# A change to a kernel

A Trainium2 kernel in Tile. Each change is traced through the code before it is run; then its result is given, and at the end why.

## The inputs

From the reference program:

~~~python
D_MODEL = 1024
BATCH = 1
SEQ = 256
DEPTH = 2
HEAD_DIM = 64
N_HEADS_DIL = D_MODEL // 128
N_HEADS_FOX = D_MODEL // 128
BRANCH_W = N_HEADS_DIL * HEAD_DIM
D_SSM = BRANCH_W
SSM_GROUP = 16
N_SSM_GROUPS = D_SSM // SSM_GROUP
SSM_STATE = 64
DT_MIN = 1e-3
DT_MAX = 1e-1
DIL_PATTERNS = ((128, 1), (512, 4), (2048, 16))
ROPE_THETA = 500000.0
ROPE_DIM = HEAD_DIM // 4
Q_BLOCK = 128
N_MEM = 256
N_HEADS_X = 4
HEAD_DIM_X = D_MODEL // N_HEADS_X
D_FF = 2816
N_EXPERTS = 8
TOP_K = 2
D_FF_EXPERT = 1408
N_DENSE = (DEPTH + 1) // 2
N_MOE = DEPTH // 2
N_BRANCH = 3
DEEPNORM_ALPHA = (2 * DEPTH) ** 0.25
DEEPNORM_BETA = (8 * DEPTH) ** -0.25
LN_EPS = 1e-5
IN_SPLITS = (D_SSM, 3 * BRANCH_W, 3 * BRANCH_W, N_HEADS_FOX, N_BRANCH * D_MODEL)
N_IN = sum(IN_SPLITS)
kernel_name = "hybrid_s5_dilated_fox_moe_deepnorm"
F32 = jnp.float32
~~~

The reference program's inputs, by name, type and shape:

~~~text
x: float32 [1, 256, 1024]
mem: float32 [1, 256, 1024]
positions: int32 [1, 256]
w_in: float32 [2, 1024, 6664]
b_forget: float32 [2, 8]
ssm_lambda_re: float32 [2, 32, 64]
ssm_lambda_im: float32 [2, 32, 64]
ssm_log_dt: float32 [2, 32]
ssm_b_re: float32 [2, 32, 64, 16]
ssm_b_im: float32 [2, 32, 64, 16]
ssm_c_re: float32 [2, 32, 16, 64]
ssm_c_im: float32 [2, 32, 16, 64]
ssm_d: float32 [2, 512]
w_glu: float32 [2, 512, 512]
w_branch: float32 [2, 3, 512, 1024]
w_mix_out: float32 [2, 1024, 1024]
ln_mix_g: float32 [2, 1024]
ln_mix_b: float32 [2, 1024]
w_xq: float32 [2, 1024, 1024]
w_xk: float32 [2, 1024, 1024]
w_xv: float32 [2, 1024, 1024]
w_xo: float32 [2, 1024, 1024]
ln_x_g: float32 [2, 1024]
ln_x_b: float32 [2, 1024]
ffn_w_gate: float32 [1, 1024, 2816]
ffn_w_up: float32 [1, 1024, 2816]
ffn_w_down: float32 [1, 2816, 1024]
moe_w_router: float32 [1, 1024, 8]
moe_b_router: float32 [1, 8]
moe_w_gate: float32 [1, 8, 1024, 1408]
moe_w_up: float32 [1, 8, 1024, 1408]
moe_w_down: float32 [1, 8, 1408, 1024]
ln_ffn_g: float32 [2, 1024]
ln_ffn_b: float32 [2, 1024]
~~~

## The kernel

This version passes the check below. Parts that the changes do not touch are left out, as marked.

~~~python
import math
import concourse.bass as bass
import concourse.tile as tile
from concourse import mybir
from concourse.masks import make_identity
F32 = mybir.dt.float32
F32R = mybir.dt.float32r
I32 = mybir.dt.int32
U32 = mybir.dt.uint32
AF = mybir.ActivationFunctionType
ALU = mybir.AluOpType
AX = mybir.AxisListType
PSUM = bass.MemoryType.PSUM
P = 128
D = 1024
KT = 8
S = 256
NT = 2
# ... lines 19 to 22 left out
NPIECE = 16
# ... lines 24 to 43 left out
class Trunk:
# ... lines 45 to 62 left out
    def after(self, units, fn):
        self.later.append([units, fn])
# ... lines 65 to 76 left out
        for _ in gen:
            pass
    def run(self):
# ... lines 80 to 84 left out
            tc.tile_pool(name="slot", bufs=18) as self.slots,
            tc.tile_pool(name="mm", bufs=3, space=PSUM) as self.mm,
            tc.tile_pool(name="aux", bufs=5, space=PSUM) as self.aux,
        ):
            self.make_plan()
            self.ident = self.const.tile([P, P], F32, name="ident")
# ... lines 91 to 102 left out
    def slot(self, shape, dt=F32, name="slot"):
        return self.slots.tile(shape, dt, name=name, tag="slot")
    def bank(self, pool, name="bank"):
        return pool.tile([P, 512], F32, name=name, tag=pool.name)
    def work(self, shape, name, dt=F32):
        return self.small.tile(shape, dt, name=name, tag="work", bufs=8)
    def sm(self, shape, name, dt=F32, bufs=2):
        return self.small.tile(shape, dt, name=name, tag=name, bufs=bufs)
    def make_plan(self):
        a = self.a
        def ws(w, k, c0, c1):
# ... lines 114 to 128 left out
        for l in range(DEPTH):
# ... lines 130 to 132 left out
            ws(w, 8, OFF_U, OFF_U + BW)
            if l == 0:
                ws(a["w_xk"][0], 8, 0, D)
            ws(w, 8, OFF_FOX, OFF_FOX + 2 * BW)
            xs(w, OFF_DIL, OFF_DIL + 3 * BW)
            for n in (2, 1):
                ws(w, 8, OFF_G + n * D, OFF_G + (n + 1) * D)
                ws(wb[n], 4, 0, D)
            ws(w, 8, OFF_G, OFF_G + BW)
            ws(a["w_glu"][l], 4, 0, BW)
            ws(w, 8, OFF_G + BW, OFF_G + D)
            ws(wb[0], 4, 0, D)
            down(a["w_mix_out"][l], KT)
            xs(a["w_xv"][l], 0, 512)
            ws(a["w_xq"][l], 8, 0, D)
            xs(a["w_xv"][l], 512, D)
            down(a["w_xo"][l], KT)
            if l == 0:
                ws(a["w_xk"][1], 8, 0, D)
            if l % 2 == 0:
                for c in range(0, DFF, 256):
                    ws(a["ffn_w_gate"][l // 2], 8, c, c + 256)
                    ws(a["ffn_w_up"][l // 2], 8, c, c + 256)
# ... lines 156 to 162 left out
    def load_raw(self, item):
        src, k, n = item
        t = self.slot([P, k, n], name="raw")
        self.nc.sync.dma_start(t, src)
        return t
    def prefetch(self, end):
        while self.issued < min(len(self.plan), end):
# ... lines 170 to 175 left out
    def split(self, raw, keep=False):
        k, n = raw.shape[1], raw.shape[2]
        if keep:
            t = self.slot([P, 2, k, n], F32R, name="split")
        else:
            t = self.splits.tile([P, 2, k, n], F32R, name="split", tag="split")
        self.nc.scalar.copy(t[:, 0], raw)
        self.nc.vector.tensor_sub(t[:, 1], raw, t[:, 0].bitcast(F32))
        return t[:, 0], t[:, 1]
    def parts(self, dst, ps, scale=1.0):
        self.nc.scalar.mul(dst[0], ps, scale)
        hi = dst[0].bitcast(F32)
        if scale == 1.0:
            self.nc.vector.tensor_sub(dst[1], ps, hi)
        else:
            self.nc.vector.scalar_tensor_tensor(dst[1], ps, scale, hi, op0=ALU.mult, op1=ALU.subtract)
    def mm3(self, ps, left, right, first, last):
        (lh, ll), (rh, rl) = left, right
        mm = self.nc.tensor.matmul
        mm(ps, lh, rh, start=first, stop=False)
        mm(ps, lh, rl, start=False, stop=False)
        mm(ps, ll, rh, start=False, stop=last)
    def gemm_ws(self, chunks, k, mov, evac):
        w = 1024 // k
        pair = 0
        for _ in range(chunks):
            raw = self.next_raw()
            n = raw.shape[2]
            ps = None
            for c in range(0, n, w):
                wh, wl = self.split(raw[:, :, c:c + w])
                for j in range(0, w, P):
                    f = (c + j) // P
                    if f % 2 == 0:
                        ps = self.bank(self.mm).rearrange("p (a b) -> p a b", a=2)
# ... lines 211 to 217 left out
    def gemm_xs(self, groups, stat, evac, mid=None):
        for g in range(groups):
            ps, held = None, []
            for half in range(2):
                raw = self.next_raw()
                n = raw.shape[2]
                if ps is None:
                    ps = [self.bank(self.mm)[:, :n] for _ in range(NT)]
                def one(t, k, parts):
                    for j in range(2):
                        s = slice(t * P, t * P + P)
                        self.mm3(ps[t], (stat[0][:, k + j, s], stat[1][:, k + j, s]),
                                 (parts[0][:, j], parts[1][:, j]), k + j == 0, k + j == KT - 1)
                for c in range(0, 4, 2):
                    parts = self.split(raw[:, c:c + 2])
                    k = half * 4 + c
                    if mid:
                        held.append((k, parts))
# ... lines 236 to 247 left out
    def banks4(self, name):
        b = [self.bank(self.mm, name) for _ in range(3)] + [self.bank(self.aux, name)]
        return [b[0:2], b[2:4]]
    def gemm_down(self, k, stat, last=3):
        ps = self.banks4("down")
        def one(t, n, kk, parts):
            s = slice(n * 512, n * 512 + 512)
            self.mm3(ps[t][n], stat(kk, t), (parts[0][:, 0, s], parts[1][:, 0, s]), kk == 0, kk == k - 1)
        tail = []
        for i in range(0, k, 2):
            raw = self.next_raw()
            for j in range(raw.shape[1]):
                parts = self.split(raw[:, j:j + 1], k - last <= i + j < k - 3)
                if i + j >= k - last:
                    tail.append((i + j, parts))
# ... lines 263 to 273 left out
    def make_constants(self):
# ... lines 275 to 279 left out
        df = self.slot([P, 4, 384], F32, name="distf")
        nc.vector.tensor_copy(df[:, 0], d)
        nc.vector.tensor_scalar(self.causal, df[:, 0], 0.0, NEG, op0=ALU.is_lt, op1=ALU.mult)
        self.tri = c.tile([P, S], F32, name="tri")
        nc.gpsimd.memset(self.tri, 1.0)
        nc.gpsimd.affine_select(self.tri, self.tri, pattern=[[1, S]], compare_op=ALU.is_ge, fill=0.0,
# ... lines 286 to 288 left out
        pf = c.tile([P, 2], F32, name="pf")
        nc.vector.tensor_copy(pf[:, 0:1], pi[:, 0:1])
        self.fsel = fs = c.tile([32, 5], F32, name="fsel")
        for b in range(1, 4):
            nc.vector.tensor_scalar(fs[:, b:b + 1], pf[:32, 0:1], 8.0 * b, None, op0=ALU.is_ge)
        nc.vector.tensor_scalar(fs[:, 0:1], fs[:, 1:2], -1.0, 1.0, op0=ALU.mult, op1=ALU.add)
        for b in range(1, 3):
            nc.vector.tensor_sub(fs[:, b:b + 1], fs[:, b:b + 1], fs[:, b + 1:b + 2])
        nc.vector.tensor_scalar_mul(fs[:, 4:5], fs[:, 0:1], -1.0)
        self.fwt = fw = c.tile([32, 6], F32, name="fwt")
        nc.vector.tensor_copy(fw[:, 0:2], fs[:, 2:4])
        nc.vector.tensor_add(fw[:, 2:3], fs[:, 0:1], fs[:, 1:2])
        nc.vector.tensor_scalar_mul(fw[:, 3:5], fs[:, 0:2], -1.0)
        nc.vector.tensor_add(fw[:, 5:6], fs[:, 2:3], fs[:, 3:4])
        fi = c.tile([32, 2, 8], I32, name="fi")
        nc.gpsimd.iota(fi[:, 0], pattern=[[-1, 8]], base=16, channel_multiplier=1)
        nc.vector.tensor_single_scalar(fi[:, 1], fi[:, 0], 7, op=ALU.bitwise_and)
        self.fmask = c.tile([32, 8], F32, name="fmask")
        nc.vector.tensor_copy(self.fmask, fi[:, 1])
        nc.vector.tensor_scalar(self.fmask, self.fmask, 0.0, None, op0=ALU.is_equal)
        self.neghalf = c.tile([P, 1], F32, name="neghalf")
        nc.gpsimd.memset(self.neghalf, -0.5)
        self.bforget = c.tile([P, DEPTH, NH], F32, name="bforget")
        src = self.a["b_forget"]
        nc.sync.dma_start(self.bforget, bass.AP(tensor=src.tensor, offset=src.offset,
                                                ap=[[0, P], [1, DEPTH * NH]]))
        yield
        nc.vector.tensor_single_scalar(pi[:, 1:2], pi[:, 0:1], 16, op=ALU.bitwise_and)
        nc.vector.tensor_copy(pf[:, 1:2], pi[:, 1:2])
        self.gmask = c.tile([P, 4], F32, name="gmask")
# ... lines 319 to 324 stand in the diff
            nc.vector.tensor_single_scalar(di, d, m, op=ALU.bitwise_and)
            nc.vector.tensor_copy(df[:, 2], di)
            nc.vector.scalar_tensor_tensor(df[:, 1], df[:, 2], 0.0, df[:, 1],
                                           op0=ALU.is_equal, op1=ALU.add)
        yield
        self.dilbias = c.tile([P, 384], F32, name="dilbias")
        nc.vector.tensor_scalar(df[:, 2], df[:, 1], 0.0, NEG, op0=ALU.is_equal, op1=ALU.mult)
        for m in (2.0, 3.0):
            nc.vector.tensor_scalar(df[:, 3], df[:, 1], m, math.log(m), op0=ALU.is_equal, op1=ALU.mult)
            nc.vector.tensor_add(df[:, 2], df[:, 2], df[:, 3])
        nc.vector.tensor_add(self.dilbias, df[:, 2], self.causal)
        self.rope_tables()
    def sincos(self, ang, sin, cosm1, w):
        nc = self.nc
        nc.vector.tensor_scalar(w, ang, 1.0 / (2 * math.pi), MAGIC, op0=ALU.mult, op1=ALU.add)
        nc.vector.tensor_scalar_add(w, w, -MAGIC)
        for part in (TWO_PI_HI, TWO_PI_MID, TWO_PI_LO):
            nc.vector.scalar_tensor_tensor(ang, w, -part, ang, op0=ALU.mult, op1=ALU.add)
        nc.vector.tensor_scalar(ang, ang, PI_SAFE, -PI_SAFE, op0=ALU.min, op1=ALU.max)
        nc.scalar.activation(sin, ang, AF.Sin)
        nc.scalar.activation(w, ang, AF.Sin, scale=0.5)
        nc.vector.scalar_tensor_tensor(cosm1, w, -2.0, w, op0=ALU.mult, op1=ALU.mult)
# ... lines 347 to 366 left out
    def to_features(self, src, t, dst):
        nc = self.nc
        for h in range(2):
            ps = self.bank(self.aux, "tp").rearrange("p (a b) -> p a b", a=4)
            for i in range(4):
                k = 4 * h + i
                nc.tensor.transpose(ps[:, i], src[:, k * P:(k + 1) * P], self.ident)
            self.parts([m[:, 4 * h:4 * h + 4, t * P:t * P + P] for m in dst], ps)
    def x_features(self, t):
        if t == 0:
            self.xt = self.new_features("xt")
        self.to_features(self.x[:, t], t, self.xt)
    def new_features(self, name):
        return (self.slot([P, KT, S], F32R, name=name + "h"), self.slot([P, KT, S], F32R, name=name + "l"))
    def load_x(self):
        self.x = self.slot([P, NT, D], name="x")
        src = self.a["x"].rearrange("o (t p) d -> p (o t) d", p=P)
        for t in range(NT):
            for h in range(2):
                s = slice(h * 512, h * 512 + 512)
                self.nc.sync.dma_start(self.x[:, t, s], src[:, t, s])
            self.prefetch(t + 1)
    def load_gb(self, g, b):
        gb = self.slot([P, 2, D], name="gb")
        for i, src in enumerate((g, b)):
            self.nc.sync.dma_start(gb[:, i], bass.AP(tensor=src.tensor, offset=src.offset,
                                                     ap=[[0, P], [1, D]]))
        return gb
    def residual(self, ps, t):
        for n in range(2):
            s = slice(n * 512, n * 512 + 512)
            self.nc.vector.scalar_tensor_tensor(self.x[:, t, s], self.x[:, t, s], ALPHA, ps[n],
                                                op0=ALU.mult, op1=ALU.add)
    def normalize(self, t, gb):
        nc = self.nc
        x = self.x[:, t]
        st = self.sm([P, 2, 6], "lnst")
        for n in range(2):
            nc.vector.bn_stats(st[:, n], x[:, n * 512:n * 512 + 512])
        mv = self.sm([P, 2], "lnmv")
        nc.vector.bn_aggr(mv, st.rearrange("p a b -> p (a b)"))
        rs = self.sm([P, 2], "lnrs")
        nc.vector.tensor_scalar_add(rs[:, 0:1], mv[:, 1:2], LN_EPS)
        nc.gpsimd.tensor_tensor(rs[:, 1:2], rs[:, 0:1], self.neghalf, op=ALU.pow)
        for n in range(2):
            s = slice(n * 512, n * 512 + 512)
            nc.vector.scalar_tensor_tensor(x[:, s], x[:, s], mv[:, 0:1], gb[:, 0, s],
                                           op0=ALU.subtract, op1=ALU.mult)
            nc.vector.scalar_tensor_tensor(x[:, s], x[:, s], rs[:, 1:2], gb[:, 1, s],
                                           op0=ALU.mult, op1=ALU.add)
    def add_norm(self, ps, gb, t):
        self.residual(ps[t], t)
        self.normalize(t, gb)
    def ssm_params(self):
        nc, c, a = self.nc, self.const, self.a
        n = DEPTH * NPIECE
        rows = self.work([n, 3, P], "lamrows")
        nc.sync.dma_start(rows[:, 0], a["ssm_lambda_re"].rearrange("l (i g) s -> (l i) (g s)", g=2))
        nc.sync.dma_start(rows[:, 1], a["ssm_lambda_im"].rearrange("l (i g) s -> (l i) (g s)", g=2))
        ldt = self.sm([n, 2], "ldt", bufs=1)
        nc.sync.dma_start(ldt, a["ssm_log_dt"].rearrange("l (i g) -> (l i) g", g=2))
        drow = self.work([DEPTH * 4, P], "drow")
        nc.sync.dma_start(drow, a["ssm_d"].rearrange("l (k p) -> (l k) p", p=P))
        nc.vector.tensor_copy(rows[:, 2].rearrange("p (g s) -> p g s", g=2),
                              ldt[:, :, None].to_broadcast([n, 2, 64]))
        yield
        ps = self.bank(self.aux, "lam")
        for j in range(3):
            nc.tensor.transpose(ps[:, j * n:(j + 1) * n], rows[:, j], self.ident[:n, :n])
        nc.tensor.transpose(ps[:, 3 * n:3 * n + 8], drow, self.ident[:8, :8])
        lam = self.work([P, 16, n], "lamw")
        nc.vector.tensor_copy(lam[:, 0:3].rearrange("p a b -> p (a b)"), ps[:, :3 * n])
# ... lines 439 to 466 stand in the diff
        nc.vector.reciprocal(den, den)
        yield
        self.quo = c.tile([P, 2, n], F32, name="quo")
        nc.vector.tensor_mul(t1, nr, lre)
        nc.vector.tensor_mul(t2, ni, lim)
        nc.vector.tensor_add(t1, t1, t2)
        nc.vector.tensor_mul(self.quo[:, 0], t1, den)
        nc.vector.tensor_mul(t1, ni, lre)
# ... lines 475 to 621 stand in the diff
        self.gelup = gp = self.slot([P, 2, 4, S], F32R, name="gelup")
        y = uy[:, 1]
        for k in range(0, 4, 2):
            ks = slice(k, k + 2)
            nc.vector.tensor_mul(w[:, 0, ks], y[:, ks], y[:, ks])
            nc.vector.tensor_scalar(w[:, 0, ks], w[:, 0, ks], 0.044715, 1.0, op0=ALU.mult, op1=ALU.add)
            nc.vector.tensor_mul(w[:, 0, ks], w[:, 0, ks], y[:, ks])
            nc.scalar.activation(w[:, 1, ks], w[:, 0, ks], AF.Tanh, scale=GELU_C)
            nc.vector.scalar_tensor_tensor(w[:, 0, ks], w[:, 1, ks], 1.0, y[:, ks], op0=ALU.add, op1=ALU.mult)
            nc.scalar.mul(gp[:, 0, ks], w[:, 0, ks], 0.5)
            nc.vector.scalar_tensor_tensor(gp[:, 1, ks], w[:, 0, ks], 0.5, gp[:, 0, ks].bitcast(F32),
                                           op0=ALU.mult, op1=ALU.subtract)
            yield
    def few_weights(self, src):
        nc = self.nc
        w = self.sm([P, KT, 8], "wfew", bufs=1)
        nc.sync.dma_start(w, src.rearrange("(k p) n -> p k n", p=P))
        wp = self.slot([P, 2, KT, 16, 8], F32R, name="wfewp")
        wide = w[:, :, None, :].to_broadcast([P, KT, 16, 8])
        nc.scalar.copy(wp[:, 0], wide)
        nc.vector.tensor_sub(wp[:, 1], wide, wp[:, 0].bitcast(F32))
        return wp.rearrange("p a k r n -> p a k (r n)")
    def few_outputs(self, wp, s):
        ps = self.bank(self.aux, "few")[:, :s.stop - s.start]
# ... lines 646 to 649 left out
        self.nc.scalar.copy(z, ps[:8])
        return z
    def forget_bias(self, l):
        nc = self.nc
        wp = self.few_weights(self.a["w_in"][l][:, OFF_F:OFF_F + NH])
        yield
        zt = self.few_outputs(wp, slice(0, S))
        yield
        ps = self.bank(self.aux, "flog")
        for t in range(NT):
            nc.tensor.transpose(ps[:, t * NH:(t + 1) * NH], zt[:, t * P:(t + 1) * P], self.ident[:8, :8])
        w = self.sm([P, 6, NT, NH], "fw", bufs=1)
        z, e, u, d, lg, m = (w[:, j] for j in range(6))
        nc.vector.tensor_add(z, ps[:, :NT * NH].rearrange("p (t h) -> p t h", t=NT),
                             self.bforget[:, l][:, None, :].to_broadcast([P, NT, NH]))
        nc.vector.scalar_tensor_tensor(e, z, -1.0, z, op0=ALU.mult, op1=ALU.min)
        nc.scalar.activation(e, e, AF.Exp)
# ... lines 667 to 675 left out
        lf = self.sm([P, NT, 4, NH], "lf", bufs=1)
        for j in range(4):
            nc.vector.scalar_tensor_tensor(lf[:, :, j], z, 0.0, lg, op0=ALU.min, op1=ALU.subtract)
        yield
        yield
        pc = self.bank(self.aux, "fcum")[:32, :S]
        nc.tensor.matmul(pc, lf[:, 0].rearrange("p j h -> p (j h)"), self.tri, start=True, stop=False)
        nc.tensor.matmul(pc[:, P:S], lf[:, 1].rearrange("p j h -> p (j h)"), self.tri[:, :P],
# ... lines 684 to 686 left out
        nc.scalar.copy(ch, pc)
        nc.vector.tensor_sub(cl, pc, ch.bitcast(F32))
        fq = self.sm([32, S], "fq", bufs=1)
        fk = self.sm([32, S], "fk", F32R, bufs=1)
        for i, dst in ((0, fq), (3, fk)):
            w = self.work([32, S], "fcw")
            nc.vector.tensor_scalar(w, ch.bitcast(F32), self.fwt[:, i:i + 1], self.fwt[:, i + 2:i + 3],
                                    op0=ALU.mult, op1=ALU.add)
            nc.vector.scalar_tensor_tensor(dst, cl, self.fwt[:, i + 1:i + 2], w, op0=ALU.mult, op1=ALU.add)
        self.forget = (fq, fk)
        yield
    def heads(self, qk, v, yt, bias, forget=False):
        nc = self.nc
        spans = ((0, slice(0, P)), (1, slice(P, 384)))
        st, py = {}, {}
        def weights(h):
            hp, j = h // 2, h % 2
            r = slice(64 * j, 64 * j + 64)
            q, k = qk[r, 0, hp], qk[r, 1, hp]
            ps = self.bank(self.aux, "sc")
            if forget:
                fq = self.work([32, S], "fqh", F32R)
                nc.gpsimd.tensor_scalar(fq, self.forget[0], self.fmask[:, h:h + 1], None, op0=ALU.mult)
            for t, cs in spans:
                ts = slice(t * P, t * P + P)
                nk = P * (t + 1)
                nc.tensor.matmul(ps[:, cs], q[:, ts], k[:, :nk], start=True, stop=not forget,
                                 tile_position=(r.start, 0))
                if forget:
                    nc.tensor.matmul(ps[:, cs], fq[:, ts], self.forget[1][:, :nk], start=False, stop=True)
            p = self.work([P, 512], "p")
            mx = self.sm([P, 6], "mx", bufs=4)
            for t, cs in spans:
                nc.vector.tensor_tensor_reduce(p[:, cs], ps[:, cs], bias[:, cs], -1.0, 3e38, op0=ALU.add,
                                               op1=ALU.min, accum_out=mx[:, t:t + 1])
            for t, cs in spans:
                nc.scalar.activation(p[:, cs], p[:, cs], AF.Exp, bias=mx[:, t:t + 1], scale=-1.0,
                                     accum_out=mx[:, 2 + t:3 + t])
            nc.vector.reciprocal(mx[:, 4:6], mx[:, 2:4])
            for t, cs in spans:
                nc.scalar.mul(p[:, cs], p[:, cs], mx[:, 4 + t:5 + t])
            return p
        def turn(p):
            pt = self.bank(self.aux, "pt")
            for c in range(3):
                nc.tensor.transpose(pt[:, c * P:(c + 1) * P], p[:, c * P:(c + 1) * P], self.ident)
            pts = self.work([P, 512], "pts")
            nc.scalar.copy(pts[:, :384], pt[:, :384])
            return pts
        def values(h, pts):
            hp, j = h // 2, h % 2
            r = slice(64 * j, 64 * j + 64)
            if j == 0:
                py[hp] = self.bank(self.aux, "py")
            o = py[hp]
            vs = slice(h * HD, (h + 1) * HD)
            nc.tensor.matmul(o[r, :S], v[:, 0, vs], pts[:, :S], start=True, stop=False,
                             tile_position=(0, r.start))
            nc.tensor.matmul(o[r, P:S], v[:, 1, vs], pts[:, S:384], start=False, stop=True,
                             tile_position=(0, r.start))
            if j == 1:
                nc.scalar.copy(yt[:, 0, hp], o[:, :S])
                nc.vector.tensor_sub(yt[:, 1, hp], o[:, :S], yt[:, 0, hp].bitcast(F32))
        for i in range(NH + 3):
# ... lines 751 to 756 left out
            yield
    def rope(self, dq, t):
        nc = self.nc
        v = dq[:, t].rearrange("p (h e) -> p h e", e=HD)
        x1, x2 = v[:, :, :8], v[:, :, 8:16]
        cc = self.rcos[:, t][:, None, :].to_broadcast([P, 16, 8])
        ss = self.rsin[:, t][:, None, :].to_broadcast([P, 16, 8])
        w = self.work([P, 4, 16, 8], "rope")
        nc.vector.tensor_mul(w[:, 0], x1, cc)
        nc.vector.tensor_mul(w[:, 1], x2, ss)
        nc.vector.tensor_mul(w[:, 2], x2, cc)
        nc.vector.tensor_mul(w[:, 3], x1, ss)
        nc.vector.tensor_sub(x1, w[:, 0], w[:, 1])
        nc.vector.tensor_add(x2, w[:, 2], w[:, 3])
    def dil_features(self, dq, dqk, j, h):
        nc = self.nc
        ps = self.bank(self.aux, "dqt").rearrange("p (a b) -> p a b", a=2)
        for i in range(2):
            c = j * BW + (2 * h + i) * P
            for t in range(NT):
                nc.tensor.transpose(ps[:, i, t * P:(t + 1) * P], dq[:, t, c:c + P], self.ident)
        if j == 0:
            nc.scalar.mul(dqk[:, 0, 2 * h:2 * h + 2], ps, HD ** -0.5)
        else:
            nc.scalar.copy(dqk[:, 1, 2 * h:2 * h + 2], ps)
    def branch(self, n, yt, gate):
        nc = self.nc
        def evac(pair, ps):
            fs = slice(2 * pair, 2 * pair + 2)
            if n == 2:
                nc.vector.scalar_tensor_tensor(self.merged[:, fs], gate[:, fs], 1.0, ps, op0=ALU.add, op1=ALU.mult)
                return
            w = self.work([P, 2, S], "brw")
            nc.vector.scalar_tensor_tensor(w, gate[:, fs], 1.0, ps, op0=ALU.add, op1=ALU.mult)
            nc.vector.tensor_add(self.merged[:, fs], self.merged[:, fs], w)
            if n == 0:
                mh, ml = self.mergedp
                nc.scalar.mul(mh[:, fs], self.merged[:, fs], 0.5)
                nc.vector.scalar_tensor_tensor(ml[:, fs], self.merged[:, fs], 0.5, mh[:, fs].bitcast(F32),
                                               op0=ALU.mult, op1=ALU.subtract)
        self.gemm_ws(2, 4, (yt[:, 0], yt[:, 1]), evac)
    def gates(self, gate, first, chunks):
        self.gemm_ws(chunks, 8, self.xt, lambda j, ps: self.nc.scalar.activation(
            gate[:, 2 * (first + j):2 * (first + j) + 2], ps, AF.Tanh, scale=0.5))
    def mixer(self, l):
        nc = self.nc
        def ssm_all():
            if l == 0:
                yield from self.ssm_params()
                yield from self.ssm_layer_params(0)
            yield from self.ssm_steps(l)
        self.x_features(0)
        vv = self.slot([P, 2, NT, BW], name="vv")
        if l == 0:
            ssm = self.side(ssm_all(), .5)
        self.gemm_xs(1, self.xt, lambda g, t, ps: nc.scalar.copy(vv[:, 0, t], ps),
                     mid=lambda: self.x_features(1))
        if l == 0:
            self.load_mem()
            for t in range(NT):
                self.after(2 + t, lambda t=t: self.to_features(self.mem[:, t], t, self.mt))
        self.uy = self.slot([P, 2, 4, S], name="uy")
        if l == 1:
            fb = self.side(self.forget_bias(l), 1)
        self.gemm_ws(2, 8, self.xt, lambda j, ps: nc.scalar.copy(self.uy[:, 0, 2 * j:2 * j + 2], ps))
# ... lines 822 to 824 left out
        if l == 1:
            ssm = self.side(ssm_all(), 0.6)
        else:
            self.rate(ssm, .9)
        if l == 0:
            self.kt = self.cross_keys()
        fqk = self.slot([P, 2, 4, S], name="fqk")
        def evac_fqk(j, ps):
            if j < 2:
                nc.scalar.mul(fqk[:, 0, 2 * j:2 * j + 2], ps, HD ** -0.5)
            else:
                nc.scalar.copy(fqk[:, 1, 2 * j - 4:2 * j - 2], ps)
        self.gemm_ws(4, 8, self.xt, evac_fqk)
        self.finish(fb)
        ytf = self.slot([P, 2, 4, S], F32R, name="ytf")
        fox = self.side(self.heads(fqk, vv[:, 0], ytf, self.causal, True), 0.9)
        dq = self.slot([P, NT, D], name="dq")
        for j in range(2):
            self.gemm_xs(1, self.xt, lambda g, t, ps: nc.scalar.copy(dq[:, t, j * BW:(j + 1) * BW], ps))
        for t in range(NT):
            self.rope(dq, t)
        dqk = self.slot([P, 2, 4, S], name="dqk")
        for i in range(4):
            self.after(2 + i // 2, lambda i=i: self.dil_features(dq, dqk, i % 2, i // 2))
        self.gemm_xs(1, self.xt, lambda g, t, ps: nc.scalar.copy(vv[:, 1, t], ps))
        self.flush()
        self.finish(fox)
        ytd = self.slot([P, 2, 4, S], F32R, name="ytd")
        dil = self.side(self.heads(dqk, vv[:, 1], ytd, self.dilbias), 0.9)
        gate = self.slot([P, KT, S], name="gate")
        self.gates(gate, 0, 4)
        self.merged = self.slot([P, KT, S], name="merged")
        self.branch(2, ytf, gate)
        gate = self.slot([P, KT, S], name="gate")
        self.gates(gate, 0, 4)
        self.finish(dil)
        self.branch(1, ytd, gate)
        gate = self.slot([P, KT, S], name="gate")
        self.gates(gate, 0, 2)
        self.finish(ssm)
        yts = self.slot([P, 2, 4, S], F32R, name="yts")
        w, gp = self.gelu, self.gelup
        def evac_glu(j, ps):
            fs = slice(2 * j, 2 * j + 2)
            nc.scalar.activation(w[:, 1, fs], ps, AF.Tanh, scale=0.5)
            nc.vector.scalar_tensor_tensor(w[:, 0, fs], w[:, 1, fs], 1.0, w[:, 0, fs], op0=ALU.add, op1=ALU.mult)
            nc.scalar.mul(yts[:, 0, fs], w[:, 0, fs], 0.25)
            nc.vector.scalar_tensor_tensor(yts[:, 1, fs], w[:, 0, fs], 0.25, yts[:, 0, fs].bitcast(F32),
                                           op0=ALU.mult, op1=ALU.subtract)
        self.gemm_ws(1, 4, (gp[:, 0], gp[:, 1]), evac_glu)
# ... lines 875 to 884 stand in the diff
        self.flush()
        return ps, gb
    def load_mem(self):
        self.mem = self.slot([P, NT, D], name="mem")
        self.nc.sync.dma_start(self.mem, self.a["mem"].rearrange("o (t p) d -> p (o t) d", p=P))
        self.mt = self.new_features("mt")
    def norm_during(self, ps, gb):
        self.add_norm(ps, gb, 0)
        self.after(1, lambda: self.add_norm(ps, gb, 1))
        self.after(3, lambda: self.x_features(0))
        self.after(6, lambda: self.x_features(1))
    def cross_keys(self):
        kt = self.new_features("xk")
        self.gemm_ws(4, 8, self.mt, lambda j, ps: self.parts([m[:, 2 * j:2 * j + 2] for m in kt], ps))
        return kt
    def cross(self, l, ps, gb):
        nc = self.nc
        vx = [self.slot([P, NT, D], F32R, name="xv") for _ in range(2)]
        def values(g):
            s = slice(g * 512, g * 512 + 512)
            self.gemm_xs(1, self.mt, lambda _, t, ps: self.parts([m[:, t, s] for m in vx], ps))
        self.norm_during(ps, gb)
# ... lines 907 to 910 left out
        at = self.new_features("at")
        st = {}
        def weights(h):
            ps = self.bank(self.aux, "xsc").rearrange("p (t m) -> p t m", t=NT)
# ... lines 915 to 918 left out
            mx = self.sm([P, 8], "xmx", bufs=4)
# ... lines 920 to 922 left out
            for t in range(NT):
                nc.scalar.activation(p[:, t * S:(t + 1) * S], ps[:, t], AF.Exp, bias=mx[:, 2 + t:3 + t],
# ... lines 925 to 929 left out
        def turn(h):
            p = st[h]
            pt = self.bank(self.aux, "xpt").rearrange("p (m q) -> p m q", m=2)
            for t in range(NT):
                for m in range(2):
                    nc.tensor.transpose(pt[:, m, t * P:(t + 1) * P], p[:, t * S + m * P:t * S + (m + 1) * P],
                                        self.ident)
            st[h] = [self.work([P, 2, S], "pts", F32R) for _ in range(2)]
            self.parts(st[h], pt)
        def combine(h):
            pts = st.pop(h)
            po = self.bank(self.aux, "xo").rearrange("p (i q) -> p i q", i=2)
# ... lines 942 to 945 left out
            hs = slice(2 * h, 2 * h + 2)
            self.parts([m[:, hs] for m in at], po)
        def evac(h, ps):
            self.parts([m[:, 2 * h:2 * h + 2] for m in qt], ps, 256 ** -0.5)
            self.after(2, lambda: weights(h))
            self.after(4, lambda: turn(h))
# ... lines 952 to 959 left out
        ps = self.gemm_down(KT, lambda k, t: tuple(m[:, k, t * P:t * P + P] for m in at), last=(3, 3)[l])
        return ps, gb
    def ffn(self, l, ps, gb):
# ... lines 963 to 968 left out
        for j in range(DFF // 256):
            if j % 2 == 0:
                hts.append(self.slot([P, 2, 4, S], F32R, name="ht"))
            if j == 5:
                setup = self.side(self.ssm_layer_params(1), 0.6)
            ht, f = hts[-1], slice(2 * (j % 2), 2 * (j % 2) + 2)
            sil = self.work([P, 2, S], "sil")
            self.gemm_ws(1, 8, self.xt, lambda _, ps: nc.scalar.activation(sil, ps, AF.Silu))
            hf = self.work([P, 2, S], "hf")
            self.gemm_ws(1, 8, self.xt, lambda _, ps: nc.vector.tensor_mul(hf, sil, ps))
            nc.scalar.copy(ht[:, 0, f], hf)
# ... lines 980 to 984 left out
        ps = self.gemm_down(DFF // P, stat, last=5)
        for t in range(NT):
            self.add_norm(ps, gb, t)
    def route(self, l):
        nc, i = self.nc, l // 2
        wp = self.few_weights(self.a["moe_w_router"][i])
        brt = self.sm([P, NE], "brt", bufs=1)
        src = self.a["moe_b_router"][i]
        nc.sync.dma_start(brt, bass.AP(tensor=src.tensor, offset=src.offset, ap=[[0, P], [1, NE]]))
        io = self.sm([P, 8], "io8", bufs=1)
        nc.gpsimd.iota(io, pattern=[[1, 8]], base=0, channel_multiplier=0, allow_small_or_imprecise_dtypes=True)
        yield
        self.key = self.sm([P, NT, NE], "key", bufs=1)
        self.gate = self.sm([P, NT, NE], "gate", bufs=1)
        sel = self.sm([P, NT, NE], "sel", bufs=1)
        pr = self.bank(self.aux, "rank")
        picks = []
        for t in range(NT):
            zt = self.few_outputs(wp, slice(t * P, t * P + P))
            ps = self.bank(self.aux, "rlog")[:, :NE]
            nc.tensor.transpose(ps, zt, self.ident[:8, :8])
            w = self.sm([P, 6, NE], "rw", bufs=2)
            ix = self.sm([P, NE], "rix", U32, bufs=2)
# ... lines 1008 to 1015 left out
            picks.append(w)
            yield
# ... lines 1018 to 1022 left out
        yield
        nc.tensor.matmul(pr[:, 2 * NE:3 * NE], self.tri[:, P:], sel[:, 0], start=True, stop=False)
        nc.tensor.matmul(pr[:, 2 * NE:3 * NE], self.tri[:, P:], sel[:, 1], start=False, stop=True)
        mxc = self.sm([P, 1], "mxc", bufs=1)
        nc.vector.tensor_reduce(mxc, pr[:, 2 * NE:3 * NE], AX.X, ALU.max)
        self.most = self.sm([P, 1], "most", I32, bufs=1)
        nc.vector.tensor_copy(self.most, mxc)
        for t, w in enumerate(picks):
            top, o1, o2, g = w[:, 1], w[:, 3], w[:, 4], w[:, 5]
            nc.vector.tensor_sub(g[:, 0:1], top[:, 1:2], top[:, 0:1])
            nc.scalar.activation(g[:, 1:2], g[:, 0:1], AF.Exp)
# ... lines 1034 to 1037 left out
            nc.vector.scalar_tensor_tensor(self.gate[:, t], o2, g[:, 4:5], o1, op0=ALU.mult, op1=ALU.add)
    def gather(self, e, base):
# ... lines 1040 to 1045 left out
        xg = (self.slot([P, KT, 2 * P], F32R, name="xgh"), self.slot([P, KT, 2 * P], F32R, name="xgl"))
        for k in range(0, KT, 2):
            ps = self.bank(self.aux, "xg").rearrange("p (a b) -> p a b", a=2)
            for i in range(2):
                for n, (t, part) in enumerate(((0, 0), (0, 1), (1, 0), (1, 1))):
                    nc.tensor.matmul(ps[:, i], self.xp[part][:, t, (k + i) * P:(k + i + 1) * P],
                                     sel[:, t].rearrange("p j s -> p (j s)"), start=n == 0, stop=n == 3)
            nc.scalar.copy(xg[0][:, k:k + 2], ps)
            nc.vector.tensor_sub(xg[1][:, k:k + 2], ps, xg[0][:, k:k + 2].bitcast(F32))
        return xg, sel
    def places(self, sel, e):
        nc = self.nc
        st = self.work([P, S], "selt", F32R)
        ps = self.bank(self.aux, "selt")
        for t in range(NT):
            nc.tensor.transpose(ps[:, t * P:(t + 1) * P], sel[:, t, e % 2].bitcast(F32), self.ident)
# ... lines 1062 to 1064 left out
        nc.scalar.copy(st, ps[:, :S])
        gs = self.sm([P, 1], "gslot", bufs=3)
# ... lines 1067 to 1141 left out
    def moe(self, l, ps, gb):
# ... lines 1143 to 1174 left out
        dst = self.out.rearrange("o (t p) d -> p (o t) d", p=P)
# ... lines 1176 to 1199 left out
~~~

## The check

Each version is built for the chip and then run in the instruction-level simulator with its race detector on. The run must end, and the outputs must be finite and agree with the reference within bounds. A version can fail by a data race, a semaphore race, a deadlock, NaN or inf, wrong values, a read of memory that it has not written, or a refusal by the build. The simulator fills memory that was never written with NaN and refuses most reads of bytes that still belong to an earlier tile. Tile gives a tile its slot at its first write; tiles of one tag take their slots in the order in which the code first writes them, while other ready work may be reordered; a deadlock over slots is found when the kernel is built. The race detector takes semaphore waits and drains, with what follows from them, as order. Queue order serves between TensorE's matmuls and transposes, except in the row-tile case below; on another engine it does not order a compute instruction's write after an earlier compute instruction's read, whatever the distance. It also counts as data races, when nothing orders them, two engines on one PSUM bank and 32-partition quadrant, reads included; two matmuls from different row tiles of one tiling mode into one bank and quadrant; and two Pool instructions in which different Q7 cores both read or both write the same 16 partitions, the cores being counted from each operand's start partition. A wait on an engine's compute instruction covers its earlier compute instructions. Most reads of SBUF or PSUM bytes last written under another tensor's name are refused, padding included.

## Change 1, to the kernel above

~~~diff
--- before.py
+++ after.py
@@ -319,6 +319,11 @@
         nc.vector.tensor_scalar(self.gmask[:, 0:1], pf[:, 1:2], 0.0, None, op0=ALU.is_equal)
         nc.vector.tensor_scalar(self.gmask[:, 1:2], pf[:, 1:2], 0.0, None, op0=ALU.is_gt)
         nc.vector.tensor_scalar_mul(self.gmask[:, 2:4], self.gmask[:, 0:2], -1.0)
+        self.hmask = c.tile([P, 2], F32, name="hmask")
+        nc.vector.tensor_scalar(self.hmask[:, 0:1], pf[:, 0:1], 64.0, None, op0=ALU.is_lt)
+        nc.vector.tensor_scalar(self.hmask[:, 1:2], pf[:, 0:1], 64.0, None, op0=ALU.is_ge)
+        self.cb = c.tile([P, 4, P], F32, name="cb")
+        nc.gpsimd.memset(self.cb, 0.0)
         di = self.work([P, 384], "disti", I32)
         nc.vector.tensor_scalar(df[:, 1], df[:, 0], 128.0, None, op0=ALU.is_le)
         for m in (3, 15):
@@ -439,28 +444,28 @@
         self.dskip = c.tile([P, DEPTH * 4], F32, name="dskip")
         nc.vector.tensor_copy(self.dskip, ps[:, 3 * n:3 * n + 8])
         lre, lim, dt, are, ang, sn, cm, w, th, e1, e2, den, t1, t2, nr, ni = (lam[:, j] for j in range(16))
-        self.rad = c.tile([P, n], F32, name="rad")
+        rad = self.sm([P, n], "rad", bufs=1)
         nc.scalar.activation(dt, dt, AF.Exp)
         nc.vector.tensor_mul(are, lre, dt)
         nc.vector.tensor_mul(ang, lim, dt)
-        nc.scalar.activation(self.rad, are, AF.Exp)
+        nc.scalar.activation(rad, are, AF.Exp)
         nc.vector.tensor_scalar(t1, are, 1.0, -1.0, op0=ALU.min, op1=ALU.max)
         nc.scalar.activation(th, t1, AF.Tanh, scale=0.5)
         nc.vector.tensor_scalar(t2, th, -1.0, 1.0, op0=ALU.mult, op1=ALU.add)
         nc.vector.reciprocal(t2, t2)
         nc.vector.scalar_tensor_tensor(e1, th, 2.0, t2, op0=ALU.mult, op1=ALU.mult)
-        nc.vector.tensor_scalar_add(e2, self.rad, -1.0)
+        nc.vector.tensor_scalar_add(e2, rad, -1.0)
         small = self.sm([P, n], "small", I32, bufs=1)
         nc.vector.tensor_tensor(small, t1, are, op=ALU.is_equal)
         nc.vector.copy_predicated(e2, small, e1)
         yield
         self.sincos(ang, sn, cm, w)
-        self.ph = c.tile([P, 2, n], F32, name="ph")
-        nc.vector.tensor_scalar_add(self.ph[:, 0], cm, 1.0)
-        nc.vector.tensor_copy(self.ph[:, 1], sn)
-        nc.vector.tensor_mul(nr, e2, self.ph[:, 0])
+        ph = self.sm([P, 2, n], "ph", bufs=1)
+        nc.vector.tensor_scalar_add(ph[:, 0], cm, 1.0)
+        nc.vector.tensor_copy(ph[:, 1], sn)
+        nc.vector.tensor_mul(nr, e2, ph[:, 0])
         nc.vector.tensor_add(nr, nr, cm)
-        nc.vector.tensor_mul(ni, self.rad, sn)
+        nc.vector.tensor_mul(ni, rad, sn)
         nc.vector.tensor_mul(den, lre, lre)
         nc.vector.tensor_mul(t1, lim, lim)
         nc.vector.tensor_add(den, den, t1)
@@ -475,147 +480,159 @@
         nc.vector.tensor_mul(t2, nr, lim)
         nc.vector.tensor_sub(t1, t1, t2)
         nc.vector.tensor_mul(self.quo[:, 1], t1, den)
-        yield
+        self.lam = c.tile([P, 2, n], F32, name="lam")
+        self.ph2 = c.tile([P, 2, n], F32, name="ph2")
+        self.rad2 = c.tile([P, n], F32, name="rad2")
+        nc.vector.tensor_mul(self.lam, ph, rad[:, None, :].to_broadcast([P, 2, n]))
+        nc.vector.tensor_mul(self.rad2, rad, rad)
+        self.double_angle(self.ph2, ph)
+        yield
+    def double_angle(self, dst, ph):
+        nc = self.nc
+        q = self.sm(list(ph.shape), f"dbl{ph.shape[2]}")
+        nc.vector.tensor_add(q[:, 0], ph[:, 0], ph[:, 1])
+        nc.vector.tensor_sub(q[:, 1], ph[:, 0], ph[:, 1])
+        nc.vector.tensor_mul(dst[:, 0], q[:, 0], q[:, 1])
+        nc.vector.scalar_tensor_tensor(dst[:, 1], ph[:, 0], 2.0, ph[:, 1], op0=ALU.mult, op1=ALU.mult)
+    def complex_mul(self, dst, src, p, w, conj=False):
+        nc = self.nc
+        a, b = src.shape[2], src.shape[3]
+        ws = []
+        for j in range(2):
+            x = w[:, j, :2 * a * b].rearrange("p (j a b) -> p j a b", j=2, b=b)
+            nc.vector.tensor_mul(x, src, p[:, j][:, None, :, None].to_broadcast([P, 2, a, b]))
+            ws.append(x)
+        sub, add = (ALU.add, ALU.subtract) if conj else (ALU.subtract, ALU.add)
+        nc.vector.tensor_tensor(dst[:, 0], ws[0][:, 0], ws[1][:, 1], op=sub)
+        nc.vector.tensor_tensor(dst[:, 1], ws[0][:, 1], ws[1][:, 0], op=add)
     def ssm_layer_params(self, l):
         nc, a = self.nc, self.a
         cols = slice(l * NPIECE, (l + 1) * NPIECE)
-        bn = self.slot([P, 4, NPIECE, 16], name="bn")
+        bc = self.slot([P, 4, 512], name="ssmbc")
+        bn, x0, x1 = (bc[:, i].rearrange("p (j i c) -> p j i c", j=2, c=16) for i in range(3))
+        cn = bc[:, 3].rearrange("p (j k s) -> p j k s", j=2, k=4)
         for j, k in enumerate(("ssm_b_re", "ssm_b_im")):
             nc.sync.dma_start(bn[:, j], a[k][l].rearrange("(i g) s c -> (g s) i c", g=2))
-        cn = self.slot([P, 2, 4, 64], name="cn")
         for j, k in enumerate(("ssm_c_re", "ssm_c_im")):
             nc.sync.dma_start(cn[:, j], a[k][l].rearrange("(k x) c s -> (x c) k s", k=4))
-        bz = self.slot([P, 2, NPIECE, 32], name="bz")
-        nc.gpsimd.memset(bz, 0.0)
-        mats = self.slot([P, 4, 4, P], name="mats")
-        yield
-        fr = self.quo[:, 0, cols][:, :, None].to_broadcast([P, NPIECE, 16])
-        fi = self.quo[:, 1, cols][:, :, None].to_broadcast([P, NPIECE, 16])
-        for j, (first, second, op) in enumerate(((0, 1, ALU.subtract), (1, 0, ALU.add))):
-            nc.vector.tensor_mul(bn[:, 2], bn[:, first], fr)
-            nc.vector.tensor_mul(bn[:, 3], bn[:, second], fi)
-            for g in range(2):
-                r = slice(64 * g, 64 * g + 64)
-                nc.vector.tensor_tensor(bz[r, j, :, 16 * g:16 * g + 16], bn[r, 2], bn[r, 3], op=op)
-            yield
-        for j in range(2):
+        w = self.slot([P, 2, 4 * S], name="ssmtmp")
+        lam = self.lam[:, :, cols]
+        yield
+        self.complex_mul(x0, bn, self.quo[:, :, cols], w)
+        yield
+        self.complex_mul(x1, x0, lam, w)
+        yield
+        bz = self.slot([P, 4, NPIECE, 2, 16], name="bz")
+        for g in range(2):
+            for i in range(2):
+                nc.scalar.activation(bz[:, 2 * i:2 * i + 2, :, g], (x0, x1)[i], AF.Copy, scale=self.hmask[:, g:g + 1])
+        bt = self.slot([P, 4, 4, P], name="ssmb")
+        yield
+        for j in range(4):
             ps = self.bank(self.aux, "btp")
             for k in range(4):
                 nc.tensor.transpose(ps[:, k * P:(k + 1) * P],
-                                    bz[:, j, 4 * k:4 * k + 4].rearrange("p i c -> p (i c)"), self.ident)
-            nc.scalar.copy(mats[:, j].rearrange("p k s -> p (k s)"), ps)
+                                    bz[:, j, 4 * k:4 * k + 4].rearrange("p i g c -> p (i g c)"), self.ident)
+            nc.scalar.copy(bt[:, j].rearrange("p k s -> p (k s)"), ps)
+            if j % 2 == 1:
+                yield
         cz = self.slot([P, 2, 4, P], name="cz")
         for j in range(2):
             for g in range(2):
-                nc.vector.tensor_scalar_mul(cz[:, j, :, 64 * g:64 * g + 64], cn[:, j],
-                                            self.gmask[:, 2 * j + g:2 * j + g + 1])
+                nc.scalar.activation(cz[:, j, :, 64 * g:64 * g + 64], cn[:, j], AF.Copy,
+                                     scale=self.gmask[:, 2 * j + g:2 * j + g + 1])
+        ct = self.slot([P, 2, 2, NPIECE, 32], name="ssmct")
         yield
         for j in range(2):
             ps = self.bank(self.aux, "ctp")
             for k in range(4):
                 nc.tensor.transpose(ps[:, k * P:(k + 1) * P], cz[:, j, k], self.ident)
-            nc.scalar.copy(mats[:, 2 + j].rearrange("p k s -> p (k s)"), ps)
-        yield
-        ec = self.slot([P, NPIECE, P], name="ec")
-        es = self.slot([P, NPIECE, P], name="es")
-        pw = self.sm([P, 2, NPIECE], "pw", bufs=2)
-        nc.vector.tensor_copy(pw, self.ph[:, :, cols])
-        nc.gpsimd.memset(ec[:, :, 0:1], 1.0)
-        nc.gpsimd.memset(es[:, :, 0:1], 0.0)
-        w = self.slot([P, 2, NPIECE, 64], name="phw")
+            nc.scalar.copy(ct[:, 0, j].rearrange("p i c -> p (i c)"), ps)
+        yield
+        ps = self.bank(self.aux, "cb")
+        for i in range(NPIECE):
+            r = slice(32 * (i % 4), 32 * (i % 4) + 32)
+            for j in range(2):
+                nc.tensor.matmul(ps[r, 32 * (i // 4):32 * (i // 4) + 32], bz[:, j, i].rearrange("p g c -> p (g c)"),
+                                 ct[:, 0, j, i], start=j == 0, stop=j == 1, tile_position=(0, r.start))
+        for q in range(4):
+            r = slice(32 * q, 32 * q + 32)
+            nc.scalar.copy(self.cb[r, :, r], ps[r, :P].rearrange("p (k c) -> p k c", k=4))
+        yield
+        self.complex_mul(ct[:, 1], ct[:, 0], lam, w, conj=True)
+        yield
+        ee = [self.slot([P, 2, 8, P], name="ssme") for _ in range(2)]
+        for e in ee:
+            nc.gpsimd.memset(e[:, 0, :, 0:1], 1.0)
+            nc.gpsimd.memset(e[:, 1, :, 0:1], 0.0)
+        pw = self.ph2[:, :, cols]
         m = 1
         while m < P:
-            halves = (slice(0, 8), slice(8, 16)) if m > 16 else (slice(0, 16),)
-            for h in halves:
-                n = h.stop - h.start
-                pc = pw[:, 0, h][:, :, None].to_broadcast([P, n, m])
-                psn = pw[:, 1, h][:, :, None].to_broadcast([P, n, m])
-                w0, w1 = w[:, 0, h, :m], w[:, 1, h, :m]
-                nc.vector.tensor_mul(w0, ec[:, h, :m], pc)
-                nc.vector.tensor_mul(w1, es[:, h, :m], psn)
-                nc.vector.tensor_sub(ec[:, h, m:2 * m], w0, w1)
-                if m > 32:
-                    yield
-                nc.vector.tensor_mul(w0, es[:, h, :m], pc)
-                nc.vector.tensor_mul(w1, ec[:, h, :m], psn)
-                nc.vector.tensor_add(es[:, h, m:2 * m], w0, w1)
+            for h, e in enumerate(ee):
+                self.complex_mul(e[:, :, :, m:2 * m], e[:, :, :, :m], pw[:, :, 8 * h:8 * h + 8], w)
                 if m > 16:
                     yield
-            p2 = self.sm([P, 2, NPIECE], "pw", bufs=2)
-            q = self.sm([P, 2, NPIECE], "pwq", bufs=2)
-            nc.vector.tensor_add(q[:, 0], pw[:, 0], pw[:, 1])
-            nc.vector.tensor_sub(q[:, 1], pw[:, 0], pw[:, 1])
-            nc.vector.tensor_mul(p2[:, 0], q[:, 0], q[:, 1])
-            nc.vector.scalar_tensor_tensor(p2[:, 1], pw[:, 0], 2.0, pw[:, 1], op0=ALU.mult, op1=ALU.mult)
-            pw = p2
             m *= 2
+            if m < P:
+                p2 = self.sm([P, 2, NPIECE], "pw", bufs=2)
+                self.double_angle(p2, pw)
+                pw = p2
             if m > 2:
                 yield
-        self.ssm[l] = dict(mats=mats, ec=ec, es=es, step=pw)
+        self.ssm[l] = bt, ct, ee
     def ssm_steps(self, l):
         nc = self.nc
-        mats, ec, es, step = (self.ssm[l][k] for k in ("mats", "ec", "es", "step"))
+        bt, ct, ee = self.ssm[l]
         uy = self.uy
-        def output(g, w):
-            k = g // 2
-            for q in range(2):
-                r = slice(32 * ((2 * g + q) % 4), 32 * ((2 * g + q) % 4) + 32)
-                for i, (j, x) in enumerate(((2, 0), (3, 1), (3, 2), (2, 3))):
-                    nc.tensor.matmul(py[r, :S], mats[:, j, k, r], w[:, x, q].rearrange("p a t -> p (a t)"),
-                                     start=i == 0, stop=i == 3, tile_position=(0, r.start))
-            if g % 2 == 1:
-                nc.vector.scalar_tensor_tensor(uy[:, 1, k], uy[:, 0, k],
-                                               self.dskip[:, l * 4 + k:l * 4 + k + 1], py[:, :S],
-                                               op0=ALU.mult, op1=ALU.add)
+        ue = uy[:, 0].rearrange("p k (c m) -> p k m c", m=2)
+        def output(k, s):
+            py = self.bank(self.aux, "ssmy").rearrange("p (m c) -> p m c", c=P)
+            rows = [slice(32 * q, 32 * q + 32) for q in range(4)]
+            nc.tensor.matmul(py[:, 0], self.cb[:, k], ue[:, k, 0], start=True, stop=False)
+            for m, dst, src in ((0, slice(1, P), slice(0, P - 1)), (1, slice(0, P), slice(0, P))):
+                for j in range(2):
+                    for q, r in enumerate(rows):
+                        nc.tensor.matmul(py[r, m, dst], ct[:, 1 - m, j, 4 * k + q], s[:, j, q, src],
+                                         start=m == 1 and j == 0, stop=j == 1, tile_position=(0, r.start))
+            nc.vector.scalar_tensor_tensor(uy[:, 1, k].rearrange("p (c m) -> p m c", m=2), ue[:, k],
+                                           self.dskip[:, l * 4 + k:l * 4 + k + 1], py[:, :2],
+                                           op0=ALU.mult, op1=ALU.add)
         last = None
-        for g in range(8):
-            k = g // 2
-            w = self.slot([P, 4, 2, 2, P], name="ssmw")
-            pcs = slice(2 * g, 2 * g + 2)
-            phase = []
-            for q in range(2):
-                i = 2 * g + q
-                r = slice(32 * (i % 4), 32 * (i % 4) + 32)
-                bu = self.bank(self.aux, "bu").rearrange("p (j t) -> p j t", j=2)
+        for k in range(4):
+            v = self.slot([P, 2, 2, 4, P], name="ssmw")
+            e = ee[k // 2][:, :, 4 * (k % 2):4 * (k % 2) + 4]
+            cc, ss = (e[:, j:j + 1].to_broadcast([P, 2, 4, P]) for j in range(2))
+            for q in range(4):
+                r = slice(32 * q, 32 * q + 32)
+                bu = self.bank(self.aux, "bu")[:, :2 * P].rearrange("p (j c) -> p j c", j=2)
                 for j in range(2):
-                    nc.tensor.matmul(bu[:, j], mats[r, j, k], uy[r, 0, k], start=True, stop=True,
-                                     tile_position=(r.start, 0))
-                bu = bu.rearrange("p j (b t) -> p j b t", b=2)
-                cc = ec[:, i:i + 1, None, :].to_broadcast([P, 2, 2, P])
-                ss = es[:, i:i + 1, None, :].to_broadcast([P, 2, 2, P])
-                phase.append((cc, ss))
-                nc.vector.tensor_mul(w[:, 0:2, q], bu, cc)
-                nc.vector.tensor_mul(w[:, 2:4, q], bu, ss)
-            nc.vector.tensor_add(w[:, 0], w[:, 0], w[:, 3])
-            nc.vector.tensor_sub(w[:, 1], w[:, 1], w[:, 2])
+                    for lag in range(2):
+                        nc.tensor.matmul(bu[:, j], bt[r, 2 * lag + j, k], ue[r, k, 1 - lag],
+                                         start=lag == 0, stop=lag == 1, tile_position=(r.start, 0))
+                nc.vector.tensor_mul(v[:, 0, :, q], bu, cc[:, :, q])
+                nc.vector.tensor_mul(v[:, 1, :, q], bu, ss[:, :, q])
+                if q == 1:
+                    yield
+            yield
+            nc.vector.tensor_add(v[:, 0, 0], v[:, 0, 0], v[:, 1, 1])
+            nc.vector.tensor_sub(v[:, 0, 1], v[:, 0, 1], v[:, 1, 0])
             yield
             if last:
                 output(*last)
-            cs = self.sm([P, 2, 2, 2], "carry", bufs=2)
-            for b in range(2):
-                for q in range(2):
-                    r = self.rad[:, l * NPIECE + 2 * g + q:l * NPIECE + 2 * g + q + 1].to_broadcast([P, P])
-                    for j in range(2):
-                        nc.vector.tensor_tensor_scan(
-                            w[:, 2 + j, q, b], r, w[:, j, q, b],
-                            0.0 if b == 0 else cs[:, 0, j, q:q + 1], op0=ALU.mult, op1=ALU.add)
-                if b == 0:
-                    end = w[:, 2:4, :, 0, P - 1]
-                    sc = step[:, 0, pcs][:, None, :].to_broadcast([P, 2, 2])
-                    sn = step[:, 1, pcs][:, None, :].to_broadcast([P, 2, 2])
-                    nc.vector.tensor_mul(cs[:, 0], end, sc)
-                    nc.vector.tensor_mul(cs[:, 1], end, sn)
-                    nc.vector.tensor_sub(cs[:, 0, 0], cs[:, 0, 0], cs[:, 1, 1])
-                    nc.vector.tensor_add(cs[:, 0, 1], cs[:, 0, 1], cs[:, 1, 0])
+            for q in range(4):
+                i = l * NPIECE + 4 * k + q
+                rad = self.rad2[:, i:i + 1].to_broadcast([P, P])
+                for j in range(2):
+                    nc.vector.tensor_tensor_scan(v[:, 1, j, q], rad, v[:, 0, j, q], 0.0, op0=ALU.mult, op1=ALU.add)
+                if q == 1:
+                    yield
             yield
-            if g % 2 == 0:
-                py = self.bank(self.aux, "ssmy")
-            for q, (cc, ss) in enumerate(phase):
-                nc.vector.tensor_mul(w[:, 0:2, q], w[:, 2:4, q], cc)
-                nc.vector.tensor_mul(w[:, 2, q], w[:, 2, q], ss[:, 0])
-                nc.vector.scalar_tensor_tensor(w[:, 3, q], w[:, 3, q], -1.0, ss[:, 0],
-                                               op0=ALU.mult, op1=ALU.mult)
-            last = (g, w)
+            nc.vector.tensor_mul(v[:, 0], v[:, 1], cc)
+            nc.vector.tensor_mul(v[:, 1], v[:, 1], ss)
+            yield
+            nc.vector.tensor_sub(v[:, 0, 0], v[:, 0, 0], v[:, 1, 1])
+            nc.vector.tensor_add(v[:, 0, 1], v[:, 0, 1], v[:, 1, 0])
+            last = (k, v[:, 0])
             yield
         output(*last)
         self.gelu = w = self.slot([P, 2, 4, S], name="gelu")
@@ -875,10 +892,9 @@
         self.gates(gate, 2, 2)
         self.mergedp = self.new_features("mg")
         self.branch(0, yts, gate)
-        if l == 1:
-            self.load_mem()
-            for t in range(NT):
-                self.after(1 + t, lambda t=t: self.to_features(self.mem[:, t], t, self.mt))
+        self.load_mem()
+        for t in range(NT):
+            self.after(1 + t, lambda t=t: self.to_features(self.mem[:, t], t, self.mt))
         gb = self.load_gb(self.a["ln_mix_g"][l], self.a["ln_mix_b"][l])
         mp = self.mergedp
         ps = self.gemm_down(KT, lambda k, t: tuple(m[:, k, t * P:t * P + P] for m in mp))
~~~

### Trace

1. The hunks in order.
- `make_constants`: adds `hmask` [128,2] and `cb` [128,4,128] in the const pool; GpSimd zeroes `cb`.
- `ssm_params`, first hunk: `rad` and `ph` move from const to `sm` tags with `bufs=1`.
- `ssm_params`, second hunk: adds const `lam`, `ph2`, `rad2` and the helpers `double_angle` and `complex_mul`.
- `ssm_layer_params`: slot tiles become `bc`, `w`, `bz`, `bt`, `cz`, `ct` and two `ee`; an aux bank "cb" takes 32 matmuls; four ScalarE copies write `self.cb`.
- `ssm_steps`: four trips; slot tile `v`, aux banks "bu" and "ssmy".
- `mixer`: the second `load_mem` runs for both layers.

2. Are the small tiles sound? `rad` and `ph` are allocated once and read only inside `ssm_params`. The tags are "dbl32" and "dbl16", with no immediately mismatched shapes. `pw` starts as a view of `ph2`; the new "pw" tiles come at m = 2, 4, ..., 64 with two slots, and each reads only its predecessor. `hmask` reads `pf[:, 0:1]`, written earlier in the same generator. Nothing is open here.

3. Do the shapes fit? `bc` is 4·512·4 = 8 KiB per partition; `bz` 4·16·2·16·4, `bt`, `ct`, each `ee`, `v` and `w` (2·1024·4) are also 8 KiB, the size of `x`. In `complex_mul` the scratch needs 2·a·b: 512 for `bn`, 1024 for `ct` (16·32·2), 1024 for `ee` at m = 64 (8·64·2). All are within `w[:, j]`, which has 1024 elements. At m = 64 the write `e[..., 64:128]` fills the last columns, so `ee` is complete. `bz` is fully written by g = 0, 1 and i = 0, 1. ScalarE takes a per-partition pointer as `scale`, and `hmask` and `gmask` are fp32 SBUF columns.

4. Who writes `cb` before its first read? `nc.gpsimd.memset(self.cb, 0.0)` sits after the first printed `yield` of `make_constants`. The lines that drive that generator are left out. The copies into `cb` come late in `ssm_layer_params`, after `gmask`, created just before, has been read for `cz`. `cb` therefore exists by then. The matmuls write `ps[r, 32*(i//4):+32]` for i = 0..15, which is all 128 partitions by 128 columns. Layer 1 rewrites only the diagonal blocks, during `ffn`, after layer 0's reads in trace order.

5. Do the written-bits hold in bank "cb"? For i = 0: quadrant 0, columns 0..31, `start` at j = 0, add at j = 1. For i = 4: quadrant 0, columns 32..63; its `start` clears the bits of quadrant 0, but group 0 has finished. The Trainium skill, "PSUM — Partial Sum Buffer", states that a first matmul clears bits and not data, over the bank on the quadrants it writes. The data of i = 0 survives. All contract over 128 rows, so there is one row tile.

6. Bank "bu": each q takes its own tile, so row tiles 0, 32, 64, 96 never share a live bank. Group j = 0 (lag 0, lag 1) ends before group j = 1 starts. Both readers are VectorE.

7. Bank "ssmy": the first matmul writes `py[:, 0]` with `start=True` on four quadrants. For m = 0 the matmuls add into columns 1..127 with bits set. For m = 1, j = 0, each q starts its own quadrant, after m = 0 is complete in queue order; j = 1 adds. `py[:, :2]` is 256 written columns, read only by VectorE. The operands are all full-height.

8. Is the algebra right? With s_c the state at t = 2c+1, s_c = λ²·s_{c-1} + λ·B·u_{2c} + B·u_{2c+1}. Lag 0 pairs `bt[r, j]` (x0) with `ue[..., 1]`, the odd tokens; lag 1 pairs `bt[r, 2+j]` (x1 = λ·x0) with the even tokens. The odd output is Re(C·s_c), from `ct[:, 0]`, which holds (C_re, −C_im) through `gmask[:, 2:4]`. The even output needs Cλ on s_{c-1}. With `conj=True`: dst0 = C_re·λ_re + (−C_im)·λ_im, the real part; dst1 = −C_im·λ_re − C_re·λ_im, minus the imaginary part. The direct term has lhsT `bz[:, j, i]` [state, c_in] and rhs `ct[:, 0, j, i]` [state, c_out], giving Re(C·B) as [c_in, c_out], the lhsT that `py[:, 0]` needs. The rotation by `ee`, the scan with `rad2` and the rotation back match. The values agree on paper.

9. Does the "slot" tag, `bufs=18`, suffice? A tile holds its slot from first write to last access. The old set-up kept `mats`, `ec`, `es` through the steps: three. The new keeps `bt`, `ct`, `ee[0]`, `ee[1]`: four. In the steps, `v` of trip k is read by `output(*last)` in trip k+1 after the next `v` is written: two live, as with the old `w`.

10. The set-up peak. At the `cz` stage `bc` (through `cn`), `w` (needed until the `ee` loop), `bz` (needed until the "cb" matmuls), `bt` and `cz` are live; `ct` joins as `bc` goes: five. The old code held `bn` or `cn`, `bz`, `mats`, then `mats`, `ec`, `es`, `w`: about four. The set-up too holds one slot more.

11. The main stream beside it in layer 0, during `cross_keys`: `x`, `xt` (2), `vv`, `mt` (2), `uy`, `kt` (2) make 9. Five SSM tiles give 14; in the steps six give 15. Later: `x`, `xt` (2), `vv`, `uy`, `kt` (2), `fqk`, `ytf`, `dq`, `dqk` make 11, and six SSM tiles give 17. With one `raw` in use the count is 18. A prefetched `raw` is the nineteenth. The prefetch depth and the scheduler of the side generators are left out.

12. Can that wait close a cycle? First writes of the tag follow code order. A `raw` allocated ahead holds a slot until its gemm runs. At the third `gemm_xs`, `dqk` is first written by `dil_features`, and `dq` is released only after those four calls. `fqk` goes only when the last fox `weights` call has read it. `ssm` is finished much later, at `self.finish(ssm)`, so its four tiles stay. With 17 long-lived tiles, the next `v` in code order needs a free slot, and the older `v` is released by `output`. Counting exactly: two `v` are live at once only after the new one has its slot, so 16 tiles plus the prefetched `raw` tiles must leave one. Two or more `raw` tiles whose consumers need `dqk` progress or aux banks held by stalled "bu" readers leave none. The old code had one slot of margin more at this point.

13. The unconditional `load_mem`: in layer 0 `mt` is now reloaded, so the first `mt` dies after `cross_keys`, which frees two slots through the mixer; step 11 already omits them at the later point. Correcting step 12: the old layer 0 held those two, so it stood at 13 + 5 = 18 by the same count, against 17 now. Layer 0 gains margin there. `self.flush()` completes the transposes before `cross` reads `mt`.

14. Layer 1. At the later point of step 11 the old count was 11 + 5 = 16 (with `kt` from the earlier keys) and the new is 17, below the 18 of old layer 0. In `ffn` from j = 5: `x`, `xt` (2), `kt` (2), up to six `ht`, `gb`, five set-up tiles and two `keep` splits, by which time four remain: about 18 before any `raw`, one above the old code. Parts of `ffn` are left out, so this total cannot be fixed; `xt` is released before `gemm_down`, giving back two.

15. Weighing. No fault is certain on the printed lines: bits, banks, shapes and algebra close. The riskiest new access is the m = 1 start in "ssmy", closed by the loop order `for m, dst, src in (...)`, which ends m = 0 first. Slot pressure in `ffn` and in the layer-0 set-up stays a possible deadlock, and SBUF growth is about 3 KiB of an unformed total. The forecast is a pass, with modest confidence.

Verdict before the run: it passes the check (chance of passing: 57 in 100).

### Result

The version passed the check.

## Why change 1 passed

A near version failed with a data race:

~~~text
PsumBankConflict: PSUM bank conflict (core 0): PE WRITE(bu_1503) and the earlier PE WRITE(bu_1503) both use PSUM bank 5, partitions 0-31, and nothing orders them: the earlier instruction is PE instruction #790 and engine PE is only synchronized with PE instructions through #756. PSUM collision: two Tensor Engine matmuls from different row tiles (stationary operands at SBUF partitions 0 and 64, tiling mode 32x128) write the same PSUM bank quadrant (partitions 0-127 and 0-127) without ordering. The PE array runs different row tiles of one tiling mode concurrently; on trn2 this is NRT error 1004 (PSUM_COLLISION) at 4 or more fp32 columns per matmul and silently wrong sums at 1-2 columns.
[cut]
~~~

From that version to this one:

~~~diff
--- before.py
+++ after.py
@@ -601,16 +601,17 @@
         for k in range(4):
             v = self.slot([P, 2, 2, 4, P], name="ssmw")
-            bu = [self.bank(self.aux, "bu").rearrange("p (j i c) -> p j i c", j=2, c=P) for _ in range(2)]
+            e = ee[k // 2][:, :, 4 * (k % 2):4 * (k % 2) + 4]
+            cc, ss = (e[:, j:j + 1].to_broadcast([P, 2, 4, P]) for j in range(2))
             for q in range(4):
                 r = slice(32 * q, 32 * q + 32)
+                bu = self.bank(self.aux, "bu")[:, :2 * P].rearrange("p (j c) -> p j c", j=2)
                 for j in range(2):
                     for lag in range(2):
-                        nc.tensor.matmul(bu[q % 2][:, j, q // 2], bt[r, 2 * lag + j, k], ue[r, k, 1 - lag],
+                        nc.tensor.matmul(bu[:, j], bt[r, 2 * lag + j, k], ue[r, k, 1 - lag],
                                          start=lag == 0, stop=lag == 1, tile_position=(r.start, 0))
-            e = ee[k // 2][:, :, 4 * (k % 2):4 * (k % 2) + 4]
-            cc, ss = (e[:, j:j + 1].to_broadcast([P, 2, 4, P]) for j in range(2))
-            for b in range(2):
-                nc.vector.tensor_mul(v[:, 0, :, b::2], bu[b], cc[:, :, b::2])
-                nc.vector.tensor_mul(v[:, 1, :, b::2], bu[b], ss[:, :, b::2])
+                nc.vector.tensor_mul(v[:, 0, :, q], bu, cc[:, :, q])
+                nc.vector.tensor_mul(v[:, 1, :, q], bu, ss[:, :, q])
+                if q == 1:
+                    yield
             yield
             nc.vector.tensor_add(v[:, 0, 0], v[:, 0, 0], v[:, 1, 1])
~~~

The most fragile place is the "bu" bank in `ssm_steps`. Each q contracts over 32 rows, `bt[r, 2 * lag + j, k]` with `tile_position=(r.start, 0)`. So q = 0..3 are four row tiles, at partitions 0, 32, 64 and 96, and each writes all 128 output partitions.

The message states the deciding rule: matmuls from different row tiles of one tiling mode run concurrently and may not write one bank quadrant unordered. The Trainium skill, "PSUM — Partial Sum Buffer", agrees, and reports error 1004 at four or more fp32 columns; these matmuls write 128.

The near version wrote `bu[q % 2][:, j, q // 2]`, so q = 0 and q = 2 shared `bu[0]`. These are the stationary partitions 0 and 64 that the message names for `bu_1503`. Their columns were disjoint, which the rule does not excuse. By the same indexing q = 1 and q = 3 shared `bu[1]`, which no message shows.

The passing version calls `self.bank(self.aux, "bu")` inside `for q in range(4)`, so each row tile has its own tile and bank. A bank is reused only after release, which follows the two `tensor_mul` reads of `bu`, and those wait on the matmuls. The version was not run on a chip.

The trace in hindsight. Step 6 decided it: "each q takes its own tile". Step 15 nevertheless named the "ssmy" start as the riskiest access, whereas the near version failed on "bu".

Step 12's "The old code had one slot of margin more" is false for layer 0. The old count there was 13 + 5 = 18 against 17 now, as step 13 corrected.

Steps 4, 11, 12 and 14 rested on left-out lines: the generator driver, the prefetch depth and parts of `ffn`. The result settles the open doubts: the build found no slot deadlock with `bufs=18`, and SBUF held the growth.

To carry over. When a change packs several matmul outputs into one PSUM tile, list the stationary start partition of each writer. Matmuls from different row tiles of one tiling mode conflict in one PSUM bank and quadrant when nothing orders them, even when their columns are disjoint; separate PSUM tiles avoid this.
